# A change to a kernel

A Trainium2 kernel in raw Bass. Each change is traced through the code before it is run; then its result is given, and at the end why.

## The inputs

From the reference program:

~~~python
D_MODEL = 1024
BATCH = 1
SEQ = 256
DEPTH = 2
CTX_LEN = 256
GRID_W = 64
CONV_DIM = 512
CONV_K = 31
NA_HEADS = 8
HEAD_DIM = 64
NA_DIM = NA_HEADS * HEAD_DIM
NA_KH_MAX = 8
NA_KW = 16
ROPE_THETA = 10000.0
FFN_DIM = 2816
FFN_CONV_K = 3
N_BRANCH = 2
EPS = 1e-6
GLU_END = 2 * CONV_DIM
QKV_END = GLU_END + 3 * NA_DIM
IN_DIM = QKV_END + N_BRANCH * D_MODEL
N_META = 16
A_HEAD_DIM = 64
A_W = D_MODEL // 2
A_HEADS = A_W // A_HEAD_DIM
IDX_HEADS = 8
IDX_DIM = 64
TOPK_MAX = 256
B_HEAD_DIM = 64
B_HALF = B_HEAD_DIM // 2
B_W = D_MODEL // 4
B_HEADS = B_W // B_HEAD_DIM
C_HEAD_DIM = 64
C_W = D_MODEL // 4
C_HEADS = C_W // C_HEAD_DIM
RET_CHUNK = 128
ROPE_BASE = 10000.0
REL_BUCKETS = 32
REL_MAX_DIST = 128
D_FF = 4 * D_MODEL
Q_BLOCK = 128
IN_SIZES = (A_W, A_W, A_W, IDX_HEADS * IDX_DIM, IDX_DIM, IDX_HEADS, B_W, B_W, B_W, C_W, C_W, C_W, C_W)
IN_COLS = sum(IN_SIZES)
_first_inputs = second_inputs
_narrow_inputs = second_inputs
_drawn_inputs = setup_inputs
def setup_inputs(seed=0):
    out = dict(first_inputs(seed))
    for name, value in second_inputs(seed + 1).items():
        if name != "x":
            out[name + "_2"] = value
    return out
def setup_inputs(seed=0):
    import zlib
    import numpy as np
    out = dict(_drawn_inputs(seed))
    spreads = {}
    factors = {'na_rpb': 4.416, 'diff_lambda_2': 3.727}
    for name, (base, spread) in spreads.items():
        noise = np.random.default_rng([zlib.crc32(name.encode()), seed]).standard_normal(out[name].shape)
        drawn = base * np.exp(spread * noise) if base else spread * noise
        out[name] = jnp.asarray(drawn.astype(out[name].dtype))
    for name, factor in factors.items():
        out[name] = (out[name] * factor).astype(out[name].dtype)
    return out
~~~

## The kernel

This version passes the check below. Parts that the changes do not touch are left out, as marked.

~~~python
import math
from contextlib import ExitStack
import concourse.bass as bass
import numpy as np
from concourse import mybir
F32 = mybir.dt.float32
F32R = mybir.dt.float32r
ALU = mybir.AluOpType
ACT = mybir.ActivationFunctionType
AXX = mybir.AxisListType.X
P = 128
D = 1024
DC = D // P
SEQ = 256
CTX = 256
DEPTH = 2
# ... lines 17 to 19 left out
GRID_W = 64
# ... lines 21 to 24 left out
HD = 64
QC = HEADS * HD // P
FF_C = 2816 // P
RPB_PAD = 128
T_BOTH = SEQ + CTX
META = 16
T2 = SEQ + META
TOPK = 64
A_HEADS = 8
IDX_HEADS = 8
B_HEADS = 4
C_HEADS = 4
FF2_C = 4 * D // P
N1, N2, N0 = META + P, T2, META
S1, S2, S0 = 0, N1, N1 + N2
# ... lines 40 to 42 left out
RING = 4
# ... lines 44 to 53 left out
N_SLABS = DEPTH * (L1_SLABS + L2_SLABS)
# ... lines 55 to 66 left out
PRM2_N = _n
# ... lines 68 to 75 stand in the diff
TAB_N = _n
def lambda_init(layer):
    return 0.8 - 0.6 * math.exp(-0.3 * layer)
def build(nc, A, out, marks):
# ... lines 80 to 93 left out
    def done(name, key, by=1):
        s = sem(GROUP.get(name, name))
        counts[GROUP.get(name, name)] += by
        assert (name, key) not in seen, (name, key)
        seen[name, key] = counts[GROUP.get(name, name)]
        return s, by
    def again(name, n):
        counts[name] += n
    def after(name, key, plus=0):
        at_ = SAME.get(name, name)
        return sem(GROUP.get(at_, at_)), marks.get((name, key), 1) + plus
    with ctx:
        top = [16512]
        def at(name, shape, dt, offset):
            t = nc.alloc_sbuf_tensor_at(name, [P, *shape], dt, offset=offset)
            return t[(slice(None),) * (len(shape) + 1)]
        def sb(name, shape, dt=F32):
            n = int(np.prod(shape)) * 4
            t = at(name, shape, dt, top[0])
            top[0] += -(-n // 32) * 32
            assert top[0] <= nc.sbuf_usable_end, name
            return t
        bank = [ctx.enter_context(nc.psum_tensor(f"bank{i}", [P, 512], F32)) for i in range(8)]
        lin, aux = bank[0:4], bank[4:8]
# ... lines 118 to 124 stand in the diff
        cvec = sb("cvec", [DC, 2])
        cth = sb("cth", [DC, 2])
# ... lines 127 to 131 left out
        eps = sb("eps", [8])
        sq = sb("sq", [2, 512])
        nb_at = top[0]
        nb = sb("nb", [4, 512])
        nt, nr = nb[:, 0:2, :], nb[:, 2:4, :]
        work = top[0]
# ... lines 138 to 146 left out
        glu_t = at("glu_t", [2, 512], F32, work)
        dn_hi = at("dn_hi", [2, 512], F32R, nb_at)
# ... lines 149 to 156 stand in the diff
        h_at = top[0]
        h_hi = sb("h_hi", [DC, T_BOTH], F32R)
# ... lines 159 to 172 left out
        V = sb("V", [4, 512])
# ... lines 174 to 182 left out
        end1 = top[0]
        cos1, sin1, win = tab1[:, 0:SEQ], tab1[:, SEQ:2 * SEQ], tab1[:, 2 * SEQ:2 * SEQ + GRID_W]
        o = h_at
# ... lines 186 to 197 stand in the diff
        o = g_at
        pj = at("pj", [L2_FRONT, T2], F32, o)
        V2 = at("V2", [3, 1024], F32, o + L2_FRONT * T2 * 4)
# ... lines 201 to 204 left out
        o_lo = at("o_lo", [DC, T2], F32R, o + DC * T2 * 4)
# ... lines 206 to 215 stand in the diff
        bc_r = pj[:, QCR:QCR + 4, :]
        vec = at("vec", [VLEN], F32, cv_at)
# ... lines 218 to 227 stand in the diff
            a, b = PRM1[name]
# ... lines 229 to 233 left out
        first = {}
        n = 0
        for kind, size in (("l1", L1_SLABS), ("l2", L2_SLABS)):
# ... lines 237 to 240 left out
        def streams(ap, layer, lo=0, hi=SEQ):
# ... lines 242 to 261 left out
        def unit_steps(t, others):
            steps = []
# ... lines 264 to 271 left out
        L2_PLAN = [("slab", c) for c in range(KI, QCR)] + [("wi", 0)]
        for n, c in enumerate(range(QCR, QB)):
            L2_PLAN += [("slab", c), ("index", 2 * n), ("index", 2 * n + 1)]
        for q in range(4):
# ... lines 276 to 289 stand in the diff
            if st[0] in ("slab", "vals"):
# ... lines 291 to 296 stand in the diff
            return slice(META if layer and not key else 0, T2)
# ... lines 298 to 301 left out
        def l2_bank(step):
            at_ = L2_AT[step[0], step[1], 0] if step[0] == "vals" else L2_AT[step]
            return at_ % 4
# ... lines 305 to 313 left out
        def _(sp):
# ... lines 315 to 382 left out
            for layer in range(DEPTH):
# ... lines 384 to 393 left out
                if layer == 0:
                    up_slab = gate + 4 * DC
                    loads(up_slab + 1)
                    sp.wait_ge(*after("merged", (0, DC - 1)))
                    tb = A["tables"]
                    sp.dma_start(oneh[0:32, 0, :], tb[0:32, TAB["onehot"][0]:TAB["onehot"][1]]).then_inc(*done("vec_in", 0, 16))
                    sp.dma_start(oneh[0:12, 1, :], tb[0:12, TAB["vmask"][0]:TAB["vmask"][1]]).then_inc(*done("vec_in", 1, 16))
                    sp.dma_start(relb[0:32, :], A["rel_bias"]).then_inc(*done("vec_in", 2, 16))
# ... lines 402 to 404 left out
                else:
                    down_slab = first["l2", 0] - FF_C
                    loads(down_slab + 7)
# ... lines 408 to 429 stand in the diff
            for r in range(2):
# ... lines 431 to 433 left out
            for c in range(DC):
                sp.wait_ge(*after("out_ready", c))
                sp.dma_start(out[c * P:(c + 1) * P, :], nb[:, c % 4, 0:SEQ]).then_inc(*done(f"stored{c % 4}", c, 16))
            for c in range(DC - 4, DC):
                sp.wait_ge(*after(f"stored{c % 4}", c))
# ... lines 439 to 441 left out
        def _(pool):
            def rest(q, it=None):
                plus = 0 if it is None else it * 8
                pool.wait_ge(sem("w_hi_ready"), q + 1 + plus)
                s = q % RING
                for p in range(LO_PIECES):
# ... lines 448 to 459 stand in the diff
            def round_weights(q, it=None):
# ... lines 461 to 469 left out
                    nxt[0] += 1
# ... lines 471 to 477 stand in the diff
            act.dma_start(tab1[:, :], tb[:, TAB["cos1"][0]:TAB["win"][1]]).then_inc(*done("tab1_in", 0, 16))
            act.dma_start(prm2[:, :, :], A["prm2"]).then_inc(*done("const2_in", 0, 16))
            act.dma_start(fin_g[:, :, :], A["fin_g"]).then_inc(*done("const2_in", 1, 16))
            act.wait_ge(*after("const_in", 1))
            act.activation(cth[:, :, :], cvec[:, :, :], ACT.Tanh, scale=0.5).then_inc(*done("c_tanh", 0))
            def ada_copy(g):
                act.wait_ge(sem("ada_slab_read"), ADA_GROUP * ADA_UNIT * (g + 1))
# ... lines 485 to 492 stand in the diff
                        ahead(slab + c)
# ... lines 494 to 497 left out
                    dst = rinv[:, 0:T] if not summed and c == 0 else sq[:, c % 2, 0:T]
                    act.activation(dst, X_[:, c, 0:T], ACT.Square).then_inc(*done("norm_sq", (tag, c)))
# ... lines 500 to 709 left out
            def network2(layer):
# ... lines 711 to 715 left out
                ahead(s)
# ... lines 717 to 727 stand in the diff
                        ahead(s + L2_AT[step])
# ... lines 729 to 735 stand in the diff
                            copy(pj[:, c, cols], ps, scale=scale).then_inc(*done("p2_out", (layer, c)))
                    elif kind == "vals":
                        ahead(s + L2_AT[step])
                        if step[2] == 3:
                            for tt in range(3):
                                n = P if tt else META
# ... lines 742 to 747 stand in the diff
                            act.wait_ge(*after("index_sum", (layer, k - 2)))
                        act.activation(relu2[:, k % 2, :], aux[k % 2][:, 0:N1 + N2], ACT.Relu)\
                            .then_inc(*done("index_relu", (layer, k)))
                    elif kind == "S" and UNITS[k][0] != "c":
# ... lines 752 to 756 left out
                        for t, (lo, n) in enumerate(tiles2(layer)):
                            m = 3 * (k % 3) + t
                            act.activation(p2[:, k % 3, lo:lo + n], aux[k % 2][:, lo:lo + n], ACT.Exp,
                                           bias=small[:, m:m + 1], accum_out=small[:, 9 + m:10 + m])\
                                .then_inc(*done("exp2", (layer, k, t)))
                    elif kind == "T" and UNITS[k][0] != "c" and UNITS[k][0::2] != ("b", 0):
# ... lines 763 to 770 stand in the diff
                        r = slice((h % 2) * HD, (h % 2) * HD + HD)
                        if name == "a":
                            dst = o_hi[r, h // 2, cols2(layer)]
                        else:
                            dst = bc_raw[r, h // 2 + (2 if name == "c" else 0), cols2(layer)]
                        copy(dst, aux[3][r, cols2(layer)]).then_inc(*done("unit_out", (layer, k)))
                    elif kind == "bc_square":
                        act.wait_ge(*after("gate2", (layer, GC + 1)))
                        act.wait_ge(*after("unit_out", (layer, C_HEADS + 2 * B_HEADS - 1)))
# ... lines 780 to 788 stand in the diff
                    elif kind == "mix" and k == 0:
# ... lines 790 to 792 left out
                for c in range(DC):
# ... lines 794 to 799 left out
                    dst = ff_sum if c == 0 else sq[:, c % 2, 0:T2]
                    act.activation(dst, H[:, c, :], ACT.Square).then_inc(*done("norm_sq", (tag, c)))
# ... lines 802 to 846 left out
        def _(pe):
            readers = {}
            def claim(b):
                if b in readers:
                    pe.wait_ge(*after(*readers.pop(b)))
# ... lines 852 to 1181 left out
            def network2(layer):
# ... lines 1183 to 1189 left out
                for step in L2_PLAN:
                    kind, k = step[0:2]
                    if kind == "slab":
# ... lines 1193 to 1195 left out
                        else:
                            chunk(s + L2_AT[step], l2_bank(step), T2, u_hi, u_lo, (layer, "p2", k), reader,
                                  t0=cols2(layer, is_key(k)).start)
                        if QCR < k < QB:
                            rope2(layer, k - 1)
                    elif kind == "vals":
# ... lines 1202 to 1204 left out
                        for j in range(2):
                            kk = 2 * q + j
                            wh, wl = (w[:, i % RING, j * 512:(j + 1) * 512] for w in (w_hi, w_lo))
                            for tt in range(3):
# ... lines 1209 to 1211 left out
                                t0 = 0 if tt == 0 else META + (tt - 1) * P
                                a, al = (x[:, kk, t0:t0 + P] for x in (u_hi, u_lo))
# ... lines 1214 to 1219 left out
                        if q == 3:
                            for tt in range(3):
# ... lines 1222 to 1243 stand in the diff
                            .then_inc(*done("index_dot", (layer, k)))
                        readers[4 + k % 2] = ("index_relu", (layer, k))
# ... lines 1246 to 1248 left out
                        turn2(layer, k)
# ... lines 1250 to 1261 stand in the diff
                for m in range(RING - 1):
# ... lines 1263 to 1319 left out
            def mix2(layer, s, m, ks):
# ... lines 1321 to 1326 left out
                elif m == 0:
                    pe.wait_ge(*after("unit_lo", (layer, A_HEADS - 1)))
# ... lines 1329 to 1334 left out
            def scores2(layer, t):
                name, h, c = UNITS[t]
                r = slice((h % 2) * HD + 32 * c, (h % 2) * HD + 32 * c + (32 if name == "b" else HD))
                Q, K = {"a": (QA, KA), "b": (QB, KB), "c": (QCR, KCR)}[name]
                q, kk = pj[r, Q + h // 2, :], pj[r, K + h // 2, :]
# ... lines 1340 to 1352 stand in the diff
                o = aux[t % 2]
                pe.matmul(o[:, S1:S1 + N1], q[:, META:META + P], kk[:, 0:N1], start=True, stop=True)
                mm = pe.matmul(o[:, S2:S2 + N2], q[:, META + P:T2], kk[:, 0:N2], start=True, stop=True)
                if layer == 0:
                    mm = pe.matmul(o[:, S0:S0 + N0], q[:, 0:P], kk[:, 0:N0], start=True, stop=True)
                mm.then_inc(*done("score2", (layer, t)))
# ... lines 1359 to 1388 stand in the diff
            pe.wait_ge(*after("c_silu", 0))
            for layer in range(DEPTH):
# ... lines 1391 to 1395 left out
        def _(dve):
            def tt(o, a, b, op):
                return dve.tensor_tensor(o, a, b, op)
            def ts(o, a, s1, op0, s2=None, op1=None):
                if op1 is None:
                    return dve.tensor_scalar(o, a, s1, None, op0)
                return dve.tensor_scalar(o, a, s1, s2, op0, op1)
            def stt(o, a, s, b, op0, op1):
                return dve.scalar_tensor_tensor(out=o, in0=a, scalar=s, in1=b, op0=op0, op1=op1)
            def inverse(ap, root, name, key):
                dve.wait_ge(*after(root, key))
                dve.reciprocal(ap, ap).then_inc(*done(name, key))
                dve.wait_ge(*after(name, key))
# ... lines 1409 to 1416 left out
                def rest(c):
                    dve.wait_ge(*after("norm_hi", (tag, c)))
                    for st, cols in streams_:
                        h = hi[:, c, cols].bitcast(F32)
                        if shift is None:
                            i = tt(lo[:, c, cols], nb[:, c % 4, cols], h, ALU.subtract)
                        else:
                            i = stt(lo[:, c, cols], nb[:, c % 4, cols], shift(c, st), h, ALU.add, ALU.subtract)
                        i.then_inc(*(done("norm_lo", (tag, c)) if st == streams_[-1][0] else done("norm_lo_part", (tag, c))))
# ... lines 1426 to 1546 left out
                def rest(h):
                    r = slice((h % 2) * HD, (h % 2) * HD + HD)
                    dve.wait_ge(*after("attn_hi", (layer, h)))
                    tt(at_lo[r, h // 2, 0:T], aux[3][r, 0:T], at_hi[r, h // 2, 0:T].bitcast(F32), ALU.subtract)\
                        .then_inc(*done("attn_lo", (layer, h)))
# ... lines 1552 to 1720 left out
            def rope2(layer, c):
# ... lines 1722 to 1724 left out
                tt(aux[1][:, cols], aux[1][:, cols], sin2[:, cols], ALU.mult).then_inc(*done("rope2_part", (layer, c)))
# ... lines 1726 to 1732 left out
                tt(src, aux[1][:, cols], src, ALU.add).then_inc(*done("rope2_out", (layer, c)))
            def biased_max(layer, t):
# ... lines 1735 to 1737 left out
                if t == C_HEADS:
                    dve.wait_ge(*after("bias2_in", (layer, len(tiles2(layer)) - 1)))
# ... lines 1740 to 1750 stand in the diff
                        .then_inc(*done("max2", (layer, t, n_)))
            def probabilities(layer, t):
                name, h, comp = UNITS[t]
                if name == "c":
                    if layer == 0:
                        dve.wait_ge(*after("tab2_in", 1))
# ... lines 1757 to 1765 stand in the diff
                dve.wait_ge(*after("exp2", (layer, t, last)))
                dve.reciprocal(small[:, 18 + m:19 + m + last], small[:, 9 + m:10 + m + last]).then_inc(*done("recip2", (layer, t)))
                dve.wait_ge(*after("recip2", (layer, t)))
                if name == "b" and comp:
                    ts(small[:, 18 + m:19 + m + last], small[:, 18 + m:19 + m + last], lam[:, 5:6], ALU.mult).then_inc(*done("recip2b", (layer, t)))
                    dve.wait_ge(*after("recip2b", (layer, t)))
                for n_, (lo, n) in enumerate(tiles2(layer)):
                    pr = p2[:, t % 3, lo:lo + n]
# ... lines 1774 to 1780 left out
            def network2(layer):
# ... lines 1782 to 1801 left out
                tt(lam[:, 4:5], lam[:, 3:4], lam[:, 2:3], ALU.subtract).then_inc(*done("lam_part", (layer, 2)))
                dve.wait_ge(*after("lam_part", (layer, 2)))
                ts(lam[:, 5:6], lam[:, 4:5], lam_i, ALU.subtract).then_inc(*done("lam_part", (layer, 3)))
                a = PRM2["dnorm"][0]
# ... lines 1806 to 1813 stand in the diff
                    dve.wait_ge(*after("unit_out", (layer, t)))
                    tt(o_lo[r, h // 2, cols2(layer)], aux[3][r, cols2(layer)], o_hi[r, h // 2, cols2(layer)].bitcast(F32), ALU.subtract)\
                        .then_inc(*done("unit_lo", (layer, h)))
                for step in VECTOR_PLAN:
# ... lines 1818 to 1827 stand in the diff
                        for t, (lo, n) in enumerate(((S1, N1), (S2, N2))):
                            w = wis[:, 8 * t + h:8 * t + h + 1]
# ... lines 1830 to 1837 left out
                        if h == IDX_HEADS - 1:
                            dve.wait_ge(*after("index_sum", (layer, h)))
                            tt(score[:, :], score[:, :], causal, ALU.add).then_inc(*done("top", (layer, 0)))
                            dve.wait_ge(*after("top", (layer, 0)))
                    elif kind == "top":
# ... lines 1843 to 1850 left out
                        if r == TOPK // 8 - 1:
                            ts(nsel[:, :], score[:, :], TAKEN / 2, ALU.is_gt, NEG, ALU.mult).then_inc(*done("selected", layer))
                            dve.wait_ge(*after("selected", layer))
                    elif kind == "slab":
                        if QCR < k < QB:
                            rope2(layer, k - 1)
                        if k >= GC:
                            dve.wait_ge(*after("p2_out", (layer, k)))
# ... lines 1859 to 1865 left out
                    elif kind == "T":
# ... lines 1867 to 1878 stand in the diff
                        else:
                            i = stt(nr[:, c % 2, cols], nt[:, c % 2, cols], par2(layer, "rnorm", c - 2), pj[:, GC + c - 2, cols],
# ... lines 1881 to 1955 left out
def shape_tables():
    t = np.zeros((P, TAB_N), np.float32)
    def put(name, v):
        a, b = TAB[name]
        t[:v.shape[0], a:b] = v
# ... lines 1961 to 1971 left out
    sel = np.zeros((P, 8))
    for g in range(4):
# ... lines 1974 to 1979 stand in the diff
    ang = np.zeros((P, SEQ), f)
# ... lines 1981 to 1997 left out
    put("causal", c)
    lg = np.log1p(-np.exp2(-5.0 - np.arange(C_HEADS)))
# ... lines 2000 to 2008 stand in the diff
    bucket = np.where(n < 16, n, np.minimum(large, 31))
    put("onehot", (bucket[None, :] == np.arange(32)[:, None]) & (dist >= 0)[None, :])
# ... lines 2011 to 2015 left out
def weight_stream(w):
    slabs = []
    def tiles(m, c0):
        return m[:, c0:c0 + P].reshape(-1, P, P).transpose(1, 0, 2).reshape(P, -1)
# ... lines 2020 to 2038 left out
    for l in range(DEPTH):
        m = w["w_in_2"][l]
        at = {"qa": 0, "ka": 512, "va": 1024, "qi": 1536, "ki": 2048, "qb": 2120, "kb": 2376, "vb": 2632,
              "qc": 2888, "kc": 3144, "vc": 3400, "gc": 3656}
        def feature(names):
# ... lines 2044 to 2050 stand in the diff
        wide(m[:, at["va"]:at["va"] + 512])
# ... lines 2052 to 2061 left out
def kernel(**inputs):
# ... lines 2063 to 2078 left out
    arrays = {
# ... lines 2080 to 2086 left out
        "fin_g": np.stack([by_feature(w["final_norm_g"]), by_feature(w["final_norm_2"])], axis=1),
        "rpb": rpb,
# ... lines 2089 to 2095 stand in the diff
        nc = bacc.Bacc("TRN2", target_bir_lowering=False, num_devices=1)
# ... lines 2097 to 2105 left out
~~~

## The check

Each version is built for the chip and then run in the instruction-level simulator with its race detector on. The run must end, and the outputs must be finite and agree with the reference within bounds. A version can fail by a data race, a semaphore race, a deadlock, NaN or inf, wrong values, a read of memory that it has not written, or a refusal by the build. The simulator fills memory that was never written with NaN and refuses most reads of bytes that still belong to an earlier tile. The race detector takes semaphore waits and drains, with what follows from them, as order. Queue order serves between TensorE's matmuls and transposes, except in the row-tile case below; on another engine it does not order a compute instruction's write after an earlier compute instruction's read, whatever the distance. It also counts as data races, when nothing orders them, two engines on one PSUM bank and 32-partition quadrant, reads included; two matmuls from different row tiles of one tiling mode into one bank and quadrant; and two Pool instructions in which different Q7 cores both read or both write the same 16 partitions, the cores being counted from each operand's start partition. A wait on an engine's compute instruction covers its earlier compute instructions. Most reads of SBUF or PSUM bytes last written under another tensor's name are refused, padding included.

## Change 1, to the kernel above

~~~diff
--- before.py
+++ after.py
@@ -68,8 +68,8 @@
 TAB = {}
 _n = 0
 for _name, _w in (("ident", P), ("ones_d", P), ("ones_c", P), ("ones_h", P), ("perm1", P), ("perm2", P),
-                  ("sel", 8), ("cos1", SEQ), ("sin1", SEQ), ("win", GRID_W),
-                  ("cos2", T2), ("sin2", T2), ("causal", N1 + N2), ("decay1", 4 * 384), ("decay0", 4 * T2),
+                  ("sel", 8), ("hsel", 16), ("cos1", SEQ), ("sin1", SEQ), ("win", GRID_W),
+                  ("cos2", T2), ("sin2", T2), ("causal", N1 + N2), ("decay", 4 * 512),
                   ("onehot", VLEN), ("vmask", VLEN)):
     TAB[_name] = (_n, _n + _w)
     _n += _w
@@ -118,7 +118,7 @@
         raw = sb("raw", [RING, SLAB])
         w_hi = sb("w_hi", [RING, SLAB], F32R)
         w_lo = sb("w_lo", [RING, SLAB], F32R)
-        cst = sb("cst", [6 * P + 8])
+        cst = sb("cst", [6 * P + 24])
         prm = sb("prm", [DEPTH, PRM1_N])
         prm2 = sb("prm2", [DEPTH, PRM2_N])
         fin_g = sb("fin_g", [2, DC])
@@ -149,8 +149,7 @@
         dn_lo = at("dn_lo", [2, 512], F32R, nb_at + 4096)
         ada_part = at("ada_part", [2, 512], F32, work + 4096)
         p2 = at("p2", [3, S_ALL], F32, work)
-        pt0 = at("pt0", [2, T2], F32, work + 5184)
-        pt1 = at("pt1", [2, 384], F32, work + 7360)
+        pt = at("pt", [2, 512], F32, work + 5184)
         relu2 = at("relu2", [2, N1 + N2], F32, work + 5184)
         x_at = top[0]
         X = sb("X", [DC, T_BOTH])
@@ -186,12 +185,10 @@
         u_hi = at("u_hi", [DC, T2], F32R, o)
         u_lo = at("u_lo", [DC, T2], F32R, o + DC * T2 * 4)
         H = at("H", [DC, T2], F32, o + 2 * DC * T2 * 4)
-        decay0 = at("decay0", [4, T2], F32, o + 3 * DC * T2 * 4)
-        assert 3 * DC * T2 * 4 + 4 * T2 * 4 <= 2 * DC * T_BOTH * 4
-        tab2 = at("tab2", [2 * T2 + N1 + N2 + 4 * 384], F32, x_at)
+        tab2 = at("tab2", [2 * T2 + N1 + N2 + 4 * 512], F32, x_at)
         cos2, sin2, causal = tab2[:, 0:T2], tab2[:, T2:2 * T2], tab2[:, 2 * T2:2 * T2 + N1 + N2]
-        decay1 = tab2[:, 2 * T2 + N1 + N2:].rearrange("p (h n) -> p h n", h=4)
-        n_tab2 = 2 * T2 + N1 + N2 + 4 * 384
+        decay = tab2[:, 2 * T2 + N1 + N2:].rearrange("p (h n) -> p h n", h=4)
+        n_tab2 = 2 * T2 + N1 + N2 + 4 * 512
         score = at("score", [N1 + N2], F32, x_at + n_tab2 * 4)
         nsel = at("nsel", [N1 + N2], F32, x_at + (n_tab2 + N1 + N2) * 4)
         assert n_tab2 + 2 * (N1 + N2) <= DC * T_BOTH
@@ -206,10 +203,9 @@
         o += 2 * DC * T2 * 4
         bias2 = at("bias2", [A_HEADS + B_HEADS, S_ALL], F32, o)
         o += (A_HEADS + B_HEADS) * S_ALL * 4
-        wi_w = at("wi_w", [2, DC, 8], F32R, o)
-        wi_r = at("wi_r", [DC, 8], F32, o + 512)
-        lamp = at("lamp", [4 * 32], F32, o + 768)
-        assert o + 1280 <= end1, (o, end1)
+        wi_t = at("wi_t", [2 * P], F32, o)
+        lamp = at("lamp", [4 * 32], F32, o + 1024)
+        assert o + 1536 <= end1, (o, end1)
         assert g_at + 2 * FF2_C * T2 * 4 <= o
         KI, QI, QCR, KCR, QB, KB, QA, KA, GC = 0, 1, 5, 7, 9, 11, 13, 17, 21
         bc_raw = pj[:, QI:QI + 4, :]
@@ -218,10 +214,12 @@
         oneh = at("oneh", [2, VLEN], F32, cv_at + VLEN * 4)
         relb = at("relb", [A_HEADS + B_HEADS], F32, cv_at + 3 * VLEN * 4)
         ff_sum = nb[:, 3, 0:T2]
+        bc_inv = sq[0:8, 0, :]
         wis, lam = small[:, 32:48], small[:, 96:104]
         ident = cst[:, 0:P]
         ones_d, ones_c, ones_h = (cst[:, i * P:(i + 1) * P] for i in (1, 2, 3))
         perm1, perm2, sel = cst[:, 4 * P:5 * P], cst[:, 5 * P:6 * P], cst[:, 6 * P:6 * P + 8]
+        hsel = cst[:, 6 * P + 8:6 * P + 24]
         by_distance = nc.dram_tensor("bias_by_distance", (A_HEADS + B_HEADS, P, VLEN), F32).ap()
         by_offset = nc.dram_tensor("rpb_by_offset", (DEPTH, HEADS, 7, GRID_W, RPB_PAD), F32).ap()
         def par(layer, name, c=None, plus=0):
@@ -276,14 +274,19 @@
             L2_PLAN += [("vals", 1, q), ("top", 2 * q), ("top", 2 * q + 1)]
         L2_PLAN += [("slab", c) for c in range(QB, QA)]
         beside = [[("slab", c)] for c in range(QA, GC)] + [[("vals", 0, q)] for q in range(4)]
-        beside += [[("slab", GC)], [("slab", GC + 1)], []]
-        beside += [[("bc_square", 0)], [("bc_root", 0), ("bc_norm", 0)]]
+        beside += [[("slab", GC)], [("slab", GC + 1)]]
+        beside += [[("bc_square", 0)], [("bc_root", 0)], [("bc_spread", 0), ("bc_norm", 0)]]
         beside += [[("bc_rest", c), ("bc_norm", c + 1)] for c in range(3)]
         beside += [[("bc_rest", 3), ("mix", 0), ("mix", 1)], [("mix", 2)]]
-        VECTOR_PLAN = list(L2_PLAN)
+        VECTOR_PLAN, SCALAR_PLAN = list(L2_PLAN), list(L2_PLAN)
         for t in range(N_UNITS + 2):
             steps = unit_steps(t, beside[t])
             L2_PLAN += steps
+            mine = {k: [st for st in steps if st[0] == k] for k in "STV"}
+            if any(st[0] in ("slab", "vals") for st in beside[t]):
+                SCALAR_PLAN += mine["V"] + mine["S"] + beside[t] + mine["T"]
+            else:
+                SCALAR_PLAN += mine["V"] + beside[t] + mine["T"] + mine["S"]
             VECTOR_PLAN += [st for k in ("T", "S", "V") for st in steps if st[0] == k] + beside[t]
         L2_AT = {}
         for st in L2_PLAN:
@@ -291,6 +294,7 @@
                 L2_AT[st] = len(L2_AT)
         assert len(L2_AT) == L2_FRONT + 8
         TILES = ((S1, N1), (S2, N2), (S0, N0))
+        CHOICE_SLAB = 18
         def tiles2(layer):
             return TILES[0:2] if layer else TILES
         def cols2(layer, key=False):
@@ -408,22 +412,17 @@
                     sp.wait_ge(*after("up_kept", layer))
                     sp.wait_ge(*after("vec_out", 0))
                     sp.dma_start(H[:, :, 0:META], A["meta"]).then_inc(*done("meta_in", 0, 16))
-                    sp.dma_start(wi_r[:, :, :], A["wi"][0]).then_inc(*done("wi_in", 0, 16))
                     sp.dma_start(lamp[:, :], A["lam"][0:1, :].to_broadcast((P, P))).then_inc(*done("lam_in", 0, 16))
-                    sp.dma_start(decay0[0:16, :, :], tb[0:16, TAB["decay0"][0]:TAB["decay0"][1]]
-                                 .rearrange("p (h n) -> p h n", h=4)).then_inc(*done("tab2_in", 0, 16))
                     for r in range(3):
                         loads(down_slab + 9 + 2 * r)
                         load_bias2(0, r)
             front = first["l2", 0]
             loads(front + 7)
             sp.wait_ge(*after("fin1", DC - 1))
-            sp.dma_start(tab2[:, :], tb[:, TAB["cos2"][0]:TAB["decay1"][1]]).then_inc(*done("tab2_in", 1, 16))
+            sp.dma_start(tab2[:, :], tb[:, TAB["cos2"][0]:TAB["decay"][1]]).then_inc(*done("tab2_in", 1, 16))
             loads(front + L2_SLABS - FF2_C)
             sp.wait_ge(*after("lam_sum", (0, 1)))
             sp.dma_start(lamp[:, :], A["lam"][1:2, :].to_broadcast((P, P))).then_inc(*done("lam_in", 1, 16))
-            sp.wait_ge(*after("wi_lo", 0))
-            sp.dma_start(wi_r[:, :, :], A["wi"][1]).then_inc(*done("wi_in", 1, 16))
             front = first["l2", 1]
             loads(front + 8)
             sp.wait_ge(*after("chunk", (0, "ff2")))
@@ -448,12 +447,27 @@
                     part = slice(p * SLAB // LO_PIECES, (p + 1) * SLAB // LO_PIECES)
                     i = pool.tensor_tensor(w_lo[:, s, part], raw[:, s, part], w_hi[:, s, part].bitcast(F32), ALU.subtract)
                 i.then_inc(sem("w_lo_ready"), 1)
-            reps = N_SLABS // 8
-            with pool.Fori(0, reps) as it:
-                for b in range(8):
-                    rest(b, it)
-            for q in range(reps * 8, N_SLABS):
-                rest(q)
+            pos = [0]
+            def rests(upto):
+                reps = (upto - pos[0]) // 8
+                if reps > 1:
+                    with pool.Fori(0, reps) as it:
+                        for b in range(8):
+                            rest(pos[0] + b, it)
+                    pos[0] += reps * 8
+                while pos[0] < upto:
+                    rest(pos[0])
+                    pos[0] += 1
+            for layer in range(DEPTH):
+                rests(first["l2", layer] + CHOICE_SLAB)
+                pool.wait_ge(*after("selected", layer))
+                for r in range(2):
+                    pool.wait_ge(*after("bias2_in", (layer, r)))
+                for h in range(A_HEADS):
+                    b = bias2[:, h, 0:N1 + N2]
+                    pool.tensor_tensor(b, b, nsel[:, :], ALU.add).then_inc(*done("bias_chosen", (layer, h)))
+                    rests(first["l2", layer] + CHOICE_SLAB + h + 1)
+            rests(N_SLABS)
         @block.scalar
         def _(act):
             nxt = [0]
@@ -471,7 +485,7 @@
             def copy(dst, src, **kw):
                 return act.activation(dst, src, ACT.Copy, **kw)
             tb = A["tables"]
-            act.dma_start(cst[:, :], tb[:, TAB["ident"][0]:TAB["sel"][1]]).then_inc(*done("const_in", 0, 16))
+            act.dma_start(cst[:, :], tb[:, TAB["ident"][0]:TAB["hsel"][1]]).then_inc(*done("const_in", 0, 16))
             act.dma_start(cvec[:, :, :], A["cvec"]).then_inc(*done("const_in", 1, 16))
             act.dma_start(X[:, :, :], A["x_in"]).then_inc(*done("x_in", 0, 16))
             act.dma_start(prm[:, :, :], A["prm1"]).then_inc(*done("prm_in", 0, 16))
@@ -485,8 +499,8 @@
                 if g >= 2:
                     act.wait_ge(*after("ada_turned", g - 2))
                 copy(ada_part[:, g % 2, :], aux[2 + g % 2][:, :]).then_inc(*done("ada_part_out", g))
-            def root(dst, mean, name, key):
-                act.activation(dst, mean, ACT.Sqrt, bias=eps[:, 0:1]).then_inc(*done(name, key))
+            def root(dst, mean, name, key, m=P):
+                act.activation(dst, mean, ACT.Sqrt, bias=eps[0:m, 0:1]).then_inc(*done(name, key))
             def norm(tag, X_, T, k_ready, summed=True, slab=None):
                 for c in range(DC):
                     if slab is not None:
@@ -717,11 +731,9 @@
                 both = [(0, slice(0, T2))]
                 norm_round((layer, 3), u_hi, None, both)
                 ahead(s + 1)
-                act.wait_ge(*after("wi_in", layer))
-                copy(wi_w[:, 0, :, :], wi_r[:, :, :]).then_inc(*done("wi_hi", layer))
                 act.wait_ge(*after("lam_sum", (layer, 1)))
                 act.activation(lam[:, 2:4], lam[:, 0:2], ACT.Exp).then_inc(*done("lam_exp", layer))
-                for step in L2_PLAN:
+                for step in SCALAR_PLAN:
                     kind, k = step[0:2]
                     if kind == "slab":
                         c = k
@@ -729,7 +741,12 @@
                         act.wait_ge(*after("chunk", (layer, "p2", c)))
                         cols = cols2(layer, is_key(c))
                         ps = lin[l2_bank(step)][:, cols]
-                        if c >= GC:
+                        if c == KI:
+                            copy(wi_t[64:72, :], lin[l2_bank(step)][64:72, META:T2]).then_inc(*done("wi_out", layer))
+                            copy(pj[0:64, c, :], ps[0:64, :]).then_inc(*done("p2_out", (layer, c)))
+                            act.wait_ge(*after("p2_out", (layer, c)))
+                            act.dma_start(pj[64:128, c, :], pj[0:64, c, :]).then_inc(*done("ki_twice", layer, 16))
+                        elif c >= GC:
                             act.activation(nt[:, c % 2, cols], ps, ACT.Tanh, scale=0.5).then_inc(*done("p2_out", (layer, c)))
                         else:
                             scale = HD ** -0.5 if QA <= c < KA or KCR <= c < QB else 32 ** -0.5 if QB <= c < KB else 1.0
@@ -742,6 +759,10 @@
                                 act.wait_ge(*after("chunk", (layer, "v2", k, tt)))
                                 copy(V2[0:n, tt, k * 512:(k + 1) * 512], lin[(l2_bank(step) + tt) % 4][0:n, :])\
                                     .then_inc(*done("v2_out", (layer, k, tt)))
+                            act.wait_ge(*after("v2_out", (layer, k, 0)))
+                            for p0 in (32, 64)[0:2 - layer]:
+                                act.dma_start(V2[p0:p0 + META, 0, k * 512:(k + 1) * 512], V2[0:META, 0, k * 512:(k + 1) * 512])\
+                                    .then_inc(*done("v2_meta", (layer, k, p0), 16))
                     elif kind == "index":
                         act.wait_ge(*after("index_dot", (layer, k)))
                         if k >= 2:
@@ -763,8 +784,7 @@
                         if k >= 2 and has_values(k - 2):
                             act.wait_ge(*after("pv2", (layer, k - 2)))
                         act.wait_ge(*after("turned2", (layer, k)))
-                        copy(pt0[0:META, k % 2, cols2(layer)], aux[k % 2][0:META, cols2(layer)]).then_inc(*done("pt2", (layer, k, 0)))
-                        copy(pt1[:, k % 2, :], aux[2][:, 0:384]).then_inc(*done("pt2", (layer, k, 1)))
+                        copy(pt[:, k % 2, :], aux[2][:, :]).then_inc(*done("pt2", (layer, k)))
                     elif kind == "V" and has_values(k):
                         name, h, _ = UNITS[k]
                         act.wait_ge(*after("pv2", (layer, k)))
@@ -780,9 +800,8 @@
                         for c in range(4):
                             act.activation(nb[:, c, cols2(layer)], bc_raw[:, c, cols2(layer)], ACT.Square).then_inc(*done("bc_sq", (layer, c)))
                     elif kind == "bc_root":
-                        for c in range(4):
-                            act.wait_ge(*after("bc_summed", (layer, c)))
-                            root(bc_r[:, c, cols2(layer)], lin[c][:, cols2(layer)], "bc_root", (layer, c))
+                        act.wait_ge(*after("bc_summed", layer))
+                        root(bc_inv[:, cols2(layer)], lin[0][0:8, cols2(layer)], "bc_root", layer, 8)
                     elif kind == "bc_rest":
                         act.wait_ge(*after("bc_normed", (layer, k)))
                         copy(o_hi[:, 4 + k, cols2(layer)], nr[:, k % 2, cols2(layer)]).then_inc(*done("bc_hi", (layer, k)))
@@ -1222,22 +1241,19 @@
                                 seen["chunk", (layer, "v2", k, tt)] = seen["slab_used", i]
                                 readers[(l2_bank(step) + tt) % 4] = ("v2_out", (layer, k, tt))
                     elif kind == "wi":
-                        pe.wait_ge(*after("wi_lo", layer))
+                        pe.wait_ge(*after("wi_out", layer))
                         claim(6)
-                        for t in range(2):
-                            for kk in range(DC):
-                                t0 = META + t * P
-                                a, al = (x[:, kk, t0:t0 + P] for x in (u_hi, u_lo))
-                                o = aux[2][:, 8 * t:8 * t + 8]
-                                pe.matmul(o, a, wi_w[:, 0, kk, :], start=kk == 0, stop=False)
-                                pe.matmul(o, al, wi_w[:, 0, kk, :], start=False, stop=False)
-                                mm = pe.matmul(o, a, wi_w[:, 1, kk, :], start=False, stop=kk == DC - 1)
+                        for i in range(2):
+                            mm = pe.matmul(aux[2][:, 8 * i:8 * i + 8], wi_t[64:72, i * P:(i + 1) * P], ident[64:72, 64:72],
+                                           start=True, stop=True)
                         mm.then_inc(*done("wi_made", layer))
-                        readers[6] = ("wi_out", layer)
+                        readers[6] = ("wi_scaled", layer)
                     elif kind == "index":
                         r = slice((k % 2) * HD, (k % 2) * HD + HD)
                         claim(4 + k % 2)
                         pe.wait_ge(*after("p2_out", (layer, QI + 3)))
+                        if k == 1:
+                            pe.wait_ge(*after("ki_twice", layer))
                         q = pj[r, QI + k // 2, :]
                         pe.matmul(aux[k % 2][:, S1:S1 + N1], q[:, META:META + P], pj[r, KI, 0:N1], start=True, stop=True)
                         pe.matmul(aux[k % 2][:, S2:S2 + N2], q[:, META + P:T2], pj[r, KI, 0:N2], start=True, stop=True)\
@@ -1250,12 +1266,21 @@
                     elif kind == "V" and has_values(k):
                         values2(layer, k)
                     elif kind == "bc_root":
+                        claim(0)
                         for c in range(4):
                             pe.wait_ge(*after("bc_sq", (layer, c)))
+                            mm = pe.matmul(lin[0][0:8, cols2(layer)], hsel[:, 6 - 2 * c:14 - 2 * c], nb[:, c, cols2(layer)], start=c == 0, stop=c == 3)
+                        mm.then_inc(*done("bc_summed", layer))
+                        readers[0] = ("bc_root", layer)
+                    elif kind == "bc_spread":
+                        pe.wait_ge(*after("bc_rinv", layer))
+                        for c in range(4):
                             claim(c)
-                            pe.matmul(lin[c][:, cols2(layer)], ones_h, nb[:, c, cols2(layer)], start=True, stop=True)\
-                                .then_inc(*done("bc_summed", (layer, c)))
-                            readers[c] = ("bc_root", (layer, c))
+                            for r in range(2):
+                                mm = pe.matmul(lin[c][r * HD:(r + 1) * HD, cols2(layer)], ident[0:8, 2 * c + r:2 * c + r + 1].to_broadcast((8, HD)),
+                                               bc_inv[:, cols2(layer)], start=True, stop=True)
+                            mm.then_inc(*done("bc_spread", (layer, c)))
+                            readers[c] = ("bc_x", (layer, c))
                     elif kind == "mix":
                         mix2(layer, s + L2_FRONT + 8, k, MIX_EARLY)
                 s += L2_FRONT + 8
@@ -1340,13 +1365,15 @@
                 if name == "c":
                     pe.wait_ge(*after("rope2_out", (layer, QB - 1)))
                     claim(4 + t % 2)
-                    pe.matmul(aux[t % 2][0:META, cols2(layer)], kk[:, 0:META], q[:, cols2(layer)], start=True, stop=True)
-                    claim(6)
-                    pe.matmul(aux[2][:, 0:256], kk[:, META:META + P], q[:, META:T2], start=True, stop=True)
-                    pe.matmul(aux[2][:, 256:384], kk[:, META + P:T2], q[:, META + P:T2], start=True, stop=True)\
+                    o = aux[t % 2]
+                    pe.matmul(o[:, 0:2 * P], kk[:, META:META + P], q[:, META:T2], start=True, stop=True)
+                    pe.matmul(o[:, 2 * P:3 * P], kk[:, META + P:T2], q[:, META + P:T2], start=True, stop=True)
+                    if layer == 0:
+                        pe.matmul(o[64:64 + META, 3 * P:3 * P + META], kk[:, 0:META], q[:, 0:META], start=True, stop=True)
+                    pe.matmul(o[0:META, 3 * P:4 * P], kk[:, 0:META], q[:, META:META + P], start=True, stop=True)
+                    pe.matmul(o[32:32 + META, 3 * P:4 * P], kk[:, 0:META], q[:, META + P:T2], start=True, stop=True)\
                         .then_inc(*done("score2", (layer, t)))
-                    readers[4 + t % 2] = ("pt2c", (layer, t, 0))
-                    readers[6] = ("pt2c", (layer, t, 1))
+                    readers[4 + t % 2] = ("pt2c", (layer, t))
                     return
                 pe.wait_ge(*after("p2_out", (layer, K + (3 if name == "a" else 1))))
                 claim(4 + t % 2)
@@ -1359,30 +1386,33 @@
                 readers[4 + t % 2] = ("exp2", (layer, t, len(tiles2(layer)) - 1))
             def turn2(layer, t):
                 pe.wait_ge(*after("prob2", (layer, t)))
-                claim(4 + t % 2)
-                pr = p2[:, t % 3, :]
-                o0 = aux[t % 2][0:META, :]
-                if layer == 0:
-                    pe.matmul(o0[:, 0:META], pr[0:META, S0:S0 + META], ident[0:META, 0:META], start=True, stop=True)
-                pe.matmul(o0[:, META:META + P], pr[:, S1:S1 + META], ident, start=True, stop=True)
-                pe.matmul(o0[:, META + P:T2], pr[:, S2:S2 + META], ident, start=True, stop=True)
                 claim(6)
-                pe.transpose(aux[2][:, 0:P], pr[:, S1 + META:S1 + META + P], ident)
-                pe.transpose(aux[2][:, P:2 * P], pr[:, S2 + META:S2 + META + P], ident)
-                pe.transpose(aux[2][:, 2 * P:3 * P], pr[:, S2 + META + P:S2 + T2], ident)\
+                pr, o = p2[:, t % 3, :], aux[2]
+                pe.transpose(o[:, 0:P], pr[:, S1 + META:S1 + META + P], ident)
+                pe.transpose(o[:, P:2 * P], pr[:, S2 + META:S2 + META + P], ident)
+                pe.transpose(o[:, 2 * P:3 * P], pr[:, S2 + META + P:S2 + T2], ident)
+                if layer == 0:
+                    pe.matmul(o[64:64 + META, 3 * P:3 * P + META], pr[0:META, S0:S0 + META], ident[0:META, 0:META], start=True, stop=True)
+                pe.matmul(o[0:META, 3 * P:4 * P], pr[:, S1:S1 + META], ident, start=True, stop=True)
+                pe.matmul(o[32:32 + META, 3 * P:4 * P], pr[:, S2:S2 + META], ident, start=True, stop=True)\
                     .then_inc(*done("turned2", (layer, t)))
-                readers[4 + t % 2] = ("pt2", (layer, t, 0))
-                readers[6] = ("pt2", (layer, t, 1))
+                readers[6] = ("pt2", (layer, t))
             def values2(layer, t):
                 name, h, _ = UNITS[t]
                 r = slice((h % 2) * HD, (h % 2) * HD + HD)
                 col = {"a": 0, "b": 512, "c": 768}[name] + h * HD
                 claim(7)
-                pe.wait_ge(*after("pt2c" if name == "c" else "pt2", (layer, t, 1)))
+                pe.wait_ge(*after("pt2c" if name == "c" else "pt2", (layer, t)))
                 pe.wait_ge(*after("v2_out", (layer, 0 if name == "a" else 1, 2)))
-                pe.matmul(aux[3][r, cols2(layer)], V2[0:META, 0, col:col + HD], pt0[0:META, t % 2, cols2(layer)], start=True, stop=False)
-                pe.matmul(aux[3][r, META:T2], V2[:, 1, col:col + HD], pt1[:, t % 2, 0:256], start=False, stop=False)
-                pe.matmul(aux[3][r, META + P:T2], V2[:, 2, col:col + HD], pt1[:, t % 2, 256:384], start=False, stop=True)\
+                if t in (0, C_HEADS + 2 * B_HEADS):
+                    pe.wait_ge(*after("v2_meta", (layer, 0 if name == "a" else 1, 32 if layer else 64)))
+                o, pr = aux[3][r, :], pt[:, t % 2, :]
+                if layer == 0:
+                    pe.matmul(o[:, 0:META], V2[64:64 + META, 0, col:col + HD], pr[64:64 + META, 3 * P:3 * P + META], start=True, stop=True)
+                pe.matmul(o[:, META:T2], V2[:, 1, col:col + HD], pr[:, 0:2 * P], start=True, stop=False)
+                pe.matmul(o[:, META:META + P], V2[0:META, 0, col:col + HD], pr[0:META, 3 * P:4 * P], start=False, stop=True)
+                pe.matmul(o[:, META + P:T2], V2[:, 2, col:col + HD], pr[:, 2 * P:3 * P], start=False, stop=False)
+                pe.matmul(o[:, META + P:T2], V2[32:32 + META, 0, col:col + HD], pr[32:32 + META, 3 * P:4 * P], start=False, stop=True)\
                     .then_inc(*done("pv2", (layer, t)))
                 readers[7] = ("unit_lo", (layer, h)) if name == "a" else ("unit_out", (layer, t))
             pe.wait_ge(*after("const_in", 1))
@@ -1740,11 +1770,10 @@
                 dve.wait_ge(*after("score2", (layer, t)))
                 n_all = sum(n for _, n in tiles2(layer))
                 s = aux[t % 2][:, 0:n_all]
+                if name == "a":
+                    dve.wait_ge(*after("bias_chosen", (layer, h)))
                 tt(s, s, bias2[:, h if name == "a" else A_HEADS + h, 0:n_all], ALU.add).then_inc(*done("biased2", (layer, t)))
                 dve.wait_ge(*after("biased2", (layer, t)))
-                if name == "a":
-                    tt(s[:, 0:N1 + N2], s[:, 0:N1 + N2], nsel[:, :], ALU.add).then_inc(*done("chosen2", (layer, t)))
-                    dve.wait_ge(*after("chosen2", (layer, t)))
                 for n_, (lo, n) in enumerate(tiles2(layer)):
                     m = 3 * (t % 3) + n_
                     dve.tensor_reduce(small[:, m:m + 1], aux[t % 2][:, lo:lo + n], AXX, ALU.max, negate=True)\
@@ -1757,9 +1786,7 @@
                     dve.wait_ge(*after("score2", (layer, t)))
                     if t >= 2:
                         dve.wait_ge(*after("pv2", (layer, t - 2)))
-                    tt(pt0[0:META, t % 2, cols2(layer)], aux[t % 2][0:META, cols2(layer)], decay0[0:META, h, cols2(layer)], ALU.mult)\
-                        .then_inc(*done("pt2c", (layer, t, 0)))
-                    tt(pt1[:, t % 2, :], aux[2][:, 0:384], decay1[:, h, :], ALU.mult).then_inc(*done("pt2c", (layer, t, 1)))
+                    tt(pt[:, t % 2, :], aux[t % 2][:, :], decay[:, h, :], ALU.mult).then_inc(*done("pt2c", (layer, t)))
                     return
                 m = 3 * (t % 3)
                 last = len(tiles2(layer)) - 1
@@ -1806,8 +1833,6 @@
                 ts(prm2[:, layer, a:a + 1], prm2[:, layer, a:a + 1], 1.0 - lam_i, ALU.mult).then_inc(*done("lam_part", (layer, 4)))
                 a = PRM2["rnorm"][0]
                 ts(prm2[:, layer, a:a + 2], prm2[:, layer, a:a + 2], 0.5, ALU.mult).then_inc(*done("lam_part", (layer, 5)))
-                dve.wait_ge(*after("wi_hi", layer))
-                tt(wi_w[:, 1, :, :], wi_r[:, :, :], wi_w[:, 0, :, :].bitcast(F32), ALU.subtract).then_inc(*done("wi_lo", layer))
                 def unit_rest(t):
                     h = UNITS[t][1]
                     r = slice((h % 2) * HD, (h % 2) * HD + HD)
@@ -1818,10 +1843,10 @@
                     kind, k = step[0:2]
                     if kind == "wi":
                         dve.wait_ge(*after("wi_made", layer))
-                        ts(wis, aux[2][:, 0:16], IDX_HEADS ** -0.5 * 64 ** -0.5, ALU.mult).then_inc(*done("wi_out", layer))
+                        ts(wis, aux[2][:, 0:16], IDX_HEADS ** -0.5 * 64 ** -0.5, ALU.mult).then_inc(*done("wi_scaled", layer))
                         if layer == 0:
                             dve.wait_ge(*after("tab2_in", 1))
-                        dve.wait_ge(*after("wi_out", layer))
+                        dve.wait_ge(*after("wi_scaled", layer))
                     elif kind == "index":
                         h = k
                         dve.wait_ge(*after("index_relu", (layer, h)))
@@ -1867,12 +1892,13 @@
                         probabilities(layer, k)
                     elif kind == "V" and UNITS[k][0] == "a":
                         unit_rest(k)
+                    elif kind == "bc_root":
+                        inverse(bc_inv[:, cols2(layer)], "bc_root", "bc_rinv", layer)
                     elif kind == "bc_norm":
                         c = k
-                        dve.wait_ge(*after("bc_root", (layer, 3)))
                         cols = cols2(layer)
-                        inverse(bc_r[:, c, cols], "bc_root", "bc_rinv", (layer, c))
-                        tt(nt[:, c % 2, cols], bc_raw[:, c, cols], bc_r[:, c, cols], ALU.mult).then_inc(*done("bc_x", (layer, c)))
+                        dve.wait_ge(*after("bc_spread", (layer, c)))
+                        tt(nt[:, c % 2, cols], bc_raw[:, c, cols], lin[c][:, cols], ALU.mult).then_inc(*done("bc_x", (layer, c)))
                         dve.wait_ge(*after("bc_x", (layer, c)))
                         if c < 2:
                             i = ts(nr[:, c % 2, cols], nt[:, c % 2, cols], par2(layer, "dnorm", 0), ALU.mult)
@@ -1974,6 +2000,9 @@
         for s in range(2):
             sel[32 * g + s, 2 * g + s] = 1
     put("sel", sel)
+    hsel = np.zeros((P, 16))
+    hsel[i, 6 + i // HD] = 1 / HD
+    put("hsel", hsel)
     f = np.float32
     pos = np.arange(SEQ)
     inv = (f(10000.0) ** (-np.arange(0, 32, 2, dtype=f) / f(32))).astype(f)
@@ -2000,9 +2029,14 @@
     def decay(keys, queries):
         d = queries[None, None, :] - keys[:, None, None]
         return np.where(d >= 0, np.exp(lg[None, :, None] * np.maximum(d, 0)), 0.0)
-    d1 = np.concatenate([decay(META + i, np.arange(META, T2)), decay(META + P + i, np.arange(META + P, T2))], axis=2)
-    put("decay1", d1.reshape(P, -1))
-    put("decay0", decay(np.arange(META), np.arange(T2)).reshape(META, -1))
+    q1, q2 = np.arange(META, META + P), np.arange(META + P, T2)
+    d = np.zeros((P, C_HEADS, 512))
+    d[:, :, 0:P], d[:, :, P:2 * P] = decay(META + i, q1), decay(META + i, q2)
+    d[:, :, 2 * P:3 * P] = decay(META + P + i, q2)
+    m = np.arange(META)
+    d[0:META, :, 3 * P:4 * P], d[32:32 + META, :, 3 * P:4 * P] = decay(m, q1), decay(m, q2)
+    d[64:64 + META, :, 3 * P:3 * P + META] = decay(m, m)
+    put("decay", d.reshape(P, -1))
     dist = T2 - 1 - np.arange(VLEN)
     n = np.maximum(dist, 0)
     large = 16 + (np.log(np.maximum(n, 1).astype(f) / f(16)) / f(math.log(8)) * f(16)).astype(np.int32)
@@ -2044,7 +2078,7 @@
             for name, n in names:
                 for c in range(n):
                     slabs.append(tiles(m, at[name] + c * P))
-        slabs.append(tiles(np.concatenate([m[:, 2048:2112]] * 2, axis=1), 0))
+        slabs.append(tiles(np.concatenate([m[:, 2048:2120], np.zeros_like(m[:, 0:56])], axis=1), 0))
         feature([("qi", 4), ("qc", 2), ("kc", 2)])
         wide(np.concatenate([m[:, at["vb"]:at["vb"] + 256], m[:, at["vc"]:at["vc"] + 256]], axis=1))
         feature([("qb", 2), ("kb", 2), ("qa", 4), ("ka", 4)])
@@ -2089,7 +2123,6 @@
         "meta": by_feature(w["meta_2"]).transpose(0, 2, 1),
         "rel_bias": w["rel_bias_2"],
         "lam": w["diff_lambda_2"].reshape(DEPTH, P),
-        "wi": w["w_in_2"][:, :, 2112:2120].reshape(DEPTH, DC, P, 8).transpose(0, 2, 1, 3),
     }
     arrays = {k: np.ascontiguousarray(v) for k, v in arrays.items()}
     def emit(marks):
~~~

### Trace

1. The diff, in order.
 - Tables: `hsel` (16) added, one `decay` (4*512) replaces `decay1`/`decay0`; `cst` becomes 6P+24.
 - `pt` [2,512] at `work + 5184` replaces `pt0`/`pt1`; `tab2` grows; `wi_t` replaces `wi_w`/`wi_r`; `bc_inv` lies in `sq`.
 - Plans: `bc_spread` added, `SCALAR_PLAN` split off, `CHOICE_SLAB = 18`.
 - SP: the `wi` and `decay0` loads go.
 - Pool: slab work in `rests`, plus eight adds `bias2 += nsel`, with waits on `selected` and `bias2_in`.
 - ACT: KI split, doubled by DMA; meta rows of `V2` copied by DMA to partitions 32 and 64; one `pt` copy.
 - PE: `wi` by matmul with `ident`; `hsel` sums in bank 0; spread into banks 0-3; new packing in `scores2`, `turn2`, `values2`.
 - DVE: waits on `bias_chosen`, one decay multiply, inverse of `bc_inv`.
 - Host tables and the KI slab change.

2. Sizes. `S_ALL` = 144+272+16 = 432, so `p2` ends at work+5184 and `pt` at work+9280, below the former end work+10432. `tab2` holds 544+416+2048 = 3008 words; with `score` and `nsel` 3840 <= 4096. `wi_t` and `lamp` need 1536 bytes after `bias2`, 256 more than before; `end1` cannot be formed. The table order cos2, sin2, causal, decay is contiguous, so the slices agree.

3. Is the new index weight right? The KI slab has 72 columns plus 56 zeros = 128. Output rows 64:72 go to `wi_t[64:72, :]`, 256 columns. PE waits `wi_out` and multiplies by `ident[64:72, 64:72]`, giving [128,8] twice in bank 6. Both use the same row tile. The second `start=True` clears bits, not data, as the Trainium skill's PSUM page states. Bank 6 is then held by `wi_scaled`. Closed.

4. Is `pj[64:128, KI]` ready? ACT waits its own `p2_out`, then issues the DMA; PE waits `ki_twice` at `k == 1`, the first odd head. Head 0 reads 0:64. Closed.

5. `V2` meta rows. In layer 0, `vals 1` issues two DMAs, sem 16 and 32; t = 0 waits key 64, value 32, the total. `vals 0` brings 64 and t = 12 waits 64. Can the later pair help the first wait? Those DMAs follow chunks that PE makes after passing t = 0's V step. Layer 1 waits 80, then 96, again totals. Closed.

6. `values2` row tiles, layer 0: rows 64:80 write bank 7, then K = 128, then rows 0:16, then K = 128, then rows 32:48. Could different row tiles of one mode race in one bank and quadrant? A full-height matmul, of another tiling mode, stands between each pair of short ones. Matmuls of different modes keep queue order, so the order passes through it. The next unit starts after `claim(7)`. Numerically, `start=True` over 16:272 sets those bits and the three later matmuls add; columns 0:16 keep their data. This rests on transitivity, with some doubt.

7. `scores2` for c and `turn2`. In a c unit all five matmuls have K = 64 at the same `r`, hence one row tile; outputs start at 0, 32 and 64. `turn2` has one short-K matmul, and K = 128 elsewhere. The full-width reads of banks 4, 5 and 6 include stale columns; `values2` reads only rows 0:16, 32:48 and 64:80 of the last block. Bank 6 was read whole for `ada_part`. For banks 4 and 5 the earlier full-width writers are left out. Stale finite values meet zero decay in layer 0 and are not read by `values2`.

8. bc norms. `hsel` column j of slice 6-2c is 6-2c+j = 6+i//64, so j = 2c+i//64; c = 0 gives rows 0,1 and c = 3 rows 6,7. ACT takes the root in `bc_inv`, DVE inverts, PE waits `bc_rinv`, and the `ident` column 2c+r broadcasts to 64 rows. DVE waits `bc_spread` and reads one PSUM input. `claim(0)` waits for the root. Writing `nt` over `nb` follows the sums through that chain. Closed.

9. Plans and Pool deadlock. Before the units there are 5+4+4+4 = 17 slabs, so 18 covers slab `QA`. `selected` needs the index heads (by slab 9) and the tops beside `vals 1`, none of which needs slab 18. Each add is followed by one more slab. `bc_square` at t = 14 needs unit 11, whose V step is t = 13. No cycle shows.

10. Data of the Pool adds. Both inputs and output are SBUF, 128 partitions, so each core stays on its own 16. DVE waits `bias_chosen` for its head; b units read `A_HEADS + h`, untouched. `nsel` is rewritten in layer 1 after DVE has waited on all eight layer-0 adds. Closed.

11. How does Pool learn that `bias2` has arrived? `for r in range(2): pool.wait_ge(*after("bias2_in", (layer, r)))`. `done` and `after` choose the semaphore by name, so all r share it. SP issues in layer 0 three loads, r = 0, 1, 2, each after `loads(down_slab + 9 + 2 * r)`. With 16 each, the marks are 16, 32, 48. Pool waits 16, then 32, with the third DMA possibly in flight.

12. Can other increments meet those waits? The Trainium skill's DMA page says a DMA adds to its semaphore from engines finishing independently, and two in flight on one semaphore can fill a count before the earlier has landed. If Pool does not already know the loads complete, load 1 can help reach 16, and load 2 can help reach 32 while load 1 lacks an engine. The ring waits between loads concern weight slabs, and `selected` depends on neither bias load. DVE's own wait is on `len(tiles2(layer)) - 1`, value 48 in layer 0, the total, so the partial waits are new. The body of `load_bias2` is left out; a wait inside it would order the loads, but no printed line shows one.

13. Weighing. The partial `bias2_in` waits in layer 0 are the first fault the printed lines support, expected on every schedule if the loads are unordered. The row-tile change in `values2` comes second and appears closed by the full-height matmuls. The forecast is a semaphore race, with a pass remaining possible through the unprinted loader.

Verdict before the run: it fails with a semaphore race (chance of passing: 48 in 100).

### Result

The version failed with a data race.

~~~text
PsumBankConflict: PSUM bank conflict (core 0): PE WRITE(bank7) and the earlier PE WRITE(bank7) both use PSUM bank 7, partitions 0-31, and nothing orders them: the earlier instruction is PE instruction #6785 and engine PE is only synchronized with PE instructions through #6784. PSUM collision: two Tensor Engine matmuls from different row tiles (stationary operands at SBUF partitions 64 and 0, tiling mode 32x64) write the same PSUM bank quadrant (partitions 0-63 and 0-63) without ordering. The PE array runs different row tiles of one tiling mode concurrently; on trn2 this is NRT error 1004 (PSUM_COLLISION) at 4 or more fp32 columns per matmul and silently wrong sums at 1-2 columns.
Prior Instruction I-10599 :  PE Matmult wait:S[v2_meta]>=32 out=[dt.float32@bank7_set:[[512, 64], [1, 16]]] in=[dt.float32@pt_79_set+65920:[[1024, 16], [1, 16]], dt.float32@V2_110_set+197376:[[3072, 16], [1, 64]]] start_tensor_calc=True stop_tensor_calc=True tile_size=(32, 64) tile_position=(64, 0) 
Current Instruction I-10601 :  PE Matmult out=[dt.float32@bank7_set+16:[[512, 64], [1, 128]]] in=[dt.float32@pt_79_set+384:[[1024, 16], [1, 128]], dt.float32@V2_110_set+768:[[3072, 16], [1, 64]]] start_tensor_calc=False stop_tensor_calc=True tile_size=(32, 64) tile_position=(0, 0) 
~~~

## Why change 1 failed

Another version passed the same check. Against the failing version:

~~~diff
--- before.py
+++ after.py
@@ -1408,10 +1408,15 @@
                     pe.wait_ge(*after("v2_meta", (layer, 0 if name == "a" else 1, 32 if layer else 64)))
                 o, pr = aux[3][r, :], pt[:, t % 2, :]
                 if layer == 0:
-                    pe.matmul(o[:, 0:META], V2[64:64 + META, 0, col:col + HD], pr[64:64 + META, 3 * P:3 * P + META], start=True, stop=True)
+                    pe.matmul(o[:, 0:META], V2[64:64 + META, 0, col:col + HD], pr[64:64 + META, 3 * P:3 * P + META], start=True, stop=True)\
+                        .then_inc(*done("pv2_part", (layer, t, 0)))
                 pe.matmul(o[:, META:T2], V2[:, 1, col:col + HD], pr[:, 0:2 * P], start=True, stop=False)
-                pe.matmul(o[:, META:META + P], V2[0:META, 0, col:col + HD], pr[0:META, 3 * P:4 * P], start=False, stop=True)
+                if layer == 0:
+                    pe.wait_ge(*after("pv2_part", (layer, t, 0)))
+                pe.matmul(o[:, META:META + P], V2[0:META, 0, col:col + HD], pr[0:META, 3 * P:4 * P], start=False, stop=False)\
+                    .then_inc(*done("pv2_part", (layer, t, 1)))
                 pe.matmul(o[:, META + P:T2], V2[:, 2, col:col + HD], pr[:, 2 * P:3 * P], start=False, stop=False)
+                pe.wait_ge(*after("pv2_part", (layer, t, 1)))
                 pe.matmul(o[:, META + P:T2], V2[32:32 + META, 0, col:col + HD], pr[32:32 + META, 3 * P:4 * P], start=False, stop=True)\
                     .then_inc(*done("pv2", (layer, t)))
                 readers[7] = ("unit_lo", (layer, h)) if name == "a" else ("unit_out", (layer, t))
~~~

In `values2`, layer 0, the new meta matmul takes `V2[64:64 + META, 0, ...]` as its stationary operand and writes `o[:, 0:META]`. After it comes a K = 128 matmul, then the one with `V2[0:META, 0, ...]` writing `o[:, META:META + P]`. Both short ones use tile size (32, 64), at row positions 64 and 0, and both write bank 7, partitions 0-63. Their columns (0-15 and 16-143) are disjoint, but the clash is counted per bank and quadrant. No wait stands between them. The message names this pair, I-10599 and I-10601, and says PE is synchronized only through #6784, while the earlier write is #6785. The full-height matmul between them gave no order.

The repair puts `.then_inc(*done("pv2_part", (layer, t, 0)))` on the first and a wait on it before the second. It does the same with key 1 between the `V2[0:META]` and `V2[32:32 + META]` matmuls, a pair of the same kind that exists in both layers. These waits are real order, so they cure the fault. The stop flag change adds no order.

The Trainium skill's PSUM page reports error 1004 for two row tiles of one tiling mode in one bank and quadrant at 4 or more fp32 columns. On a chip this sequence, with a full-height matmul between, was not run.

The trace in hindsight. Step 6 found the right place and closed it wrongly: "Matmuls of different modes keep queue order, so the order passes through it." That treated queue order as passing from one short matmul through the K = 128 matmul to the next. No printed line supports it. The check says queue order serves "except in the row-tile case below", and `values2` printed no wait between stationary rows 64, 0 and 32, all writing `aux[3][r, :]`.

Steps 11 to 13 ranked `bias2_in` first, as "expected on every schedule if the loads are unordered". The passing version keeps those Pool waits for r = 0 and 1 with a third layer-0 load, and no semaphore race was reported. That part of the forecast was false; its "if" was never established.

Step 7 called the c unit's matmuls "the same `r`, hence one row tile"; that is right. Its claim that `turn2` has one short-K matmul is right too.

To carry over. When a change splits a contraction into short-K matmuls whose stationary operands start at different partitions, check that every pair from different row tiles of one tiling mode writing one PSUM bank and quadrant has a semaphore wait or an explicit drain between them. A full-height matmul in between does not count as order for this checker.
